# A change to a kernel

A Trainium2 kernel in raw Bass. Each change is traced through the code before it is run; then its result is given, and at the end why.

## The reference

~~~python
import jax, jax.numpy as jnp
from jax import lax
import numpy as np
D_MODEL = 1024
BATCH = 1
SEQ = 1024
DEPTH = 1
DEC_BATCH = 8
DEC_SEQ = 1
PAST_LEN = 4096
PAGE_SIZE = 128
N_HEADS = 8
HEAD_DIM = 64
ATT_DIM = N_HEADS * HEAD_DIM
CONV_DIM = D_MODEL - ATT_DIM
CONV_GROUPS = 8
CONV_WIDTH = 3
Q_BLOCK = 128
EPS = 1e-6
SB_BIAS_INIT = -8.0
PROJ_WIDTHS = (CONV_DIM, CONV_DIM, CONV_DIM, CONV_DIM, ATT_DIM, ATT_DIM, ATT_DIM, ATT_DIM)
PROJ_DIM = 4 * CONV_DIM + 4 * ATT_DIM
kernel_name = "hymba_shortconv_stickbreaking_decode_step"
def _rmsnorm(x, g):
    xf = x.astype(jnp.float32)
    y = xf * lax.rsqrt(jnp.mean(xf * xf, axis=-1, keepdims=True) + EPS)
    return (y * g.astype(jnp.float32)).astype(x.dtype)
def _split_points():
    pts, acc = [], 0
    for w in PROJ_WIDTHS[:-1]:
        acc += w
        pts.append(acc)
    return pts
def _stick_breaking(q, k, v, b_sb, q_pos, k_pos):
    z = jnp.einsum('bqhd,bkhd->bhqk', q, k).astype(jnp.float32) * (HEAD_DIM ** -0.5)
    z = z + b_sb.astype(jnp.float32)[None, :, None, None]
    mask = k_pos[None, :] < q_pos[:, None]
    log_keep = jnp.where(mask, jax.nn.log_sigmoid(-z), 0.0)
    after = lax.cumsum(log_keep, axis=3, reverse=True) - log_keep
    a = jnp.where(mask, jnp.exp(jax.nn.log_sigmoid(z) + after), 0.0)
    return jnp.einsum('bhqk,bkhd->bqhd', a.astype(v.dtype), v)
def _prompt_attend(q, k, v, b_sb):
    B, S, H, Dh = q.shape
    nb = S // Q_BLOCK
    qb = q.reshape(B, nb, Q_BLOCK, H, Dh).transpose(1, 0, 2, 3, 4)
    k_pos = jnp.arange(S, dtype=jnp.int32)
    def block(args):
        q_blk, i = args
        q_pos = i * Q_BLOCK + jnp.arange(Q_BLOCK, dtype=jnp.int32)
        return _stick_breaking(q_blk, k, v, b_sb, q_pos, k_pos)
    o = lax.map(block, (qb, jnp.arange(nb, dtype=jnp.int32)))
    return o.transpose(1, 0, 2, 3, 4).reshape(B, S, H, Dh)
def _sample_attend(q, k, v, b_sb, pool_k, pool_v, page_table):
    Bd, L, H, Dh = q.shape
    past = page_table.shape[1] * pool_k.shape[1]
    past_k = pool_k[page_table].reshape(Bd, past, H, Dh)
    past_v = pool_v[page_table].reshape(Bd, past, H, Dh)
    kk = jnp.concatenate([past_k, k], axis=1)
    vv = jnp.concatenate([past_v, v], axis=1)
    q_pos = past + jnp.arange(L, dtype=jnp.int32)
    k_pos = jnp.arange(past + L, dtype=jnp.int32)
    return _stick_breaking(q, kk, vv, b_sb, q_pos, k_pos)
def _mixer_layer(x, c, conv_prev, attend, w_ada, b_ada, g_pre, w_in, conv_w,
                 g_conv, b_sb, g_attn, w_out, g_post):
    Bsz, L, _ = x.shape
    shift, scale, gate = jnp.split(jax.nn.silu(c) @ w_ada + b_ada, 3, axis=-1)
    h = _rmsnorm(x, g_pre) * (1 + scale[:, None]) + shift[:, None]
    p = h @ w_in
    hc, bc, cc, gc, q, k, v, ga = jnp.split(p, _split_points(), axis=-1)
    u = cc * hc
    u_pad = jnp.concatenate([conv_prev.astype(u.dtype), u], axis=1)
    conv_y = sum(conv_w[i] * u_pad[:, i:i + L] for i in range(CONV_WIDTH))
    new_conv = u_pad[:, L:]
    ya = _rmsnorm(bc * conv_y, g_conv) * jax.nn.silu(gc)
    q = q.reshape(Bsz, L, N_HEADS, HEAD_DIM)
    k = k.reshape(Bsz, L, N_HEADS, HEAD_DIM)
    v = v.reshape(Bsz, L, N_HEADS, HEAD_DIM)
    o = attend(q, k, v, b_sb).reshape(Bsz, L, ATT_DIM)
    yb = _rmsnorm(o, g_attn) * jax.nn.silu(ga)
    m = jnp.concatenate([ya, yb], axis=-1) @ w_out
    y = x + gate[:, None] * _rmsnorm(m, g_post)
    return y, k, v, new_conv
def setup_inputs(seed: int = 0) -> dict:
    key = jax.random.key(seed)
    ks = jax.random.split(key, 20)
    n_pages = PAST_LEN // PAGE_SIZE
    n_used = DEC_BATCH * n_pages
    n_pool = n_used + max(1, n_used // 4)
    f32 = jnp.float32
    D = D_MODEL
    page_table = jax.random.permutation(ks[0], n_pool)[:n_used].reshape(DEC_BATCH, n_pages).astype(jnp.int32)
    return {
        "x_prompt": jax.random.normal(ks[1], (BATCH, SEQ, D), f32),
        "x_sample": jax.random.normal(ks[2], (DEC_BATCH, DEC_SEQ, D), f32),
        "c_prompt": jax.random.normal(ks[3], (BATCH, D), f32),
        "c_sample": jax.random.normal(ks[4], (DEC_BATCH, D), f32),
        "cache_k": jax.random.normal(ks[5], (DEPTH, n_pool, PAGE_SIZE, N_HEADS, HEAD_DIM), f32),
        "cache_v": jax.random.normal(ks[6], (DEPTH, n_pool, PAGE_SIZE, N_HEADS, HEAD_DIM), f32),
        "state_conv": jax.random.normal(ks[7], (DEPTH, DEC_BATCH, CONV_WIDTH - 1, CONV_DIM), f32),
        "page_table": page_table,
        "w_ada": jax.random.normal(ks[8], (DEPTH, D, 3 * D), f32) * (0.5 * D ** -0.5),
        "b_ada": jax.random.normal(ks[9], (DEPTH, 3 * D), f32) * 0.02,
        "g_pre": 1.0 + 0.01 * jax.random.normal(ks[10], (DEPTH, D), f32),
        "w_in": jax.random.normal(ks[11], (DEPTH, D, PROJ_DIM), f32) * D ** -0.5,
        "conv_w": jax.random.normal(ks[12], (DEPTH, CONV_WIDTH, CONV_DIM), f32) * CONV_WIDTH ** -0.5,
        "g_conv": 1.0 + 0.01 * jax.random.normal(ks[13], (DEPTH, CONV_DIM), f32),
        "b_sb": SB_BIAS_INIT + 0.1 * jax.random.normal(ks[17], (DEPTH, N_HEADS), f32),
        "g_attn": 1.0 + 0.01 * jax.random.normal(ks[14], (DEPTH, ATT_DIM), f32),
        "w_out": jax.random.normal(ks[15], (DEPTH, CONV_DIM + ATT_DIM, D), f32) * (CONV_DIM + ATT_DIM) ** -0.5,
        "g_post": 1.0 + 0.01 * jax.random.normal(ks[16], (DEPTH, D), f32),
    }
def reference(x_prompt, x_sample, c_prompt, c_sample, cache_k, cache_v, state_conv,
              page_table, w_ada, b_ada, g_pre, w_in, conv_w, g_conv, b_sb, g_attn, w_out, g_post):
    xp, xs = x_prompt, x_sample
    kp_l, vp_l, cp_l, ks_l, vs_l, cs_l = [], [], [], [], [], []
    for l in range(DEPTH):
        weights = (w_ada[l], b_ada[l], g_pre[l], w_in[l], conv_w[l], g_conv[l],
                   b_sb[l], g_attn[l], w_out[l], g_post[l])
        conv0 = jnp.zeros((xp.shape[0], CONV_WIDTH - 1, CONV_DIM), xp.dtype)
        xp, kp, vp, cp = _mixer_layer(xp, c_prompt, conv0, _prompt_attend, *weights)
        pool_k, pool_v = cache_k[l], cache_v[l]
        attend_s = lambda q, k, v, b, pk=pool_k, pv=pool_v: _sample_attend(q, k, v, b, pk, pv, page_table)
        xs, ksn, vsn, csn = _mixer_layer(xs, c_sample, state_conv[l], attend_s, *weights)
        kp_l.append(kp); vp_l.append(vp); cp_l.append(cp)
        ks_l.append(ksn); vs_l.append(vsn); cs_l.append(csn)
    return (xp, xs, jnp.stack(kp_l), jnp.stack(vp_l), jnp.stack(cp_l),
            jnp.stack(ks_l), jnp.stack(vs_l), jnp.stack(cs_l))
_drawn_inputs = setup_inputs
def setup_inputs(seed=0):
    import zlib
    import numpy as np
    out = dict(_drawn_inputs(seed))
    spreads = {}
    factors = {'g_pre': 4.568, 'g_conv': 8.0, 'b_sb': 7.991, 'g_attn': 8.0, 'g_post': 8.0}
    for name, (base, spread) in spreads.items():
        noise = np.random.default_rng([zlib.crc32(name.encode()), seed]).standard_normal(out[name].shape)
        drawn = base * np.exp(spread * noise) if base else spread * noise
        out[name] = __import__('jax').numpy.asarray(drawn.astype(out[name].dtype))
    for name, factor in factors.items():
        out[name] = (out[name] * factor).astype(out[name].dtype)
    return out
~~~

## The kernel

This version passes the check below. Parts that the changes do not touch are left out, as marked.

~~~python
from contextlib import ExitStack
import concourse.bass as bass
from concourse import mybir
F32 = mybir.dt.float32
BF16 = mybir.dt.bfloat16
I32 = mybir.dt.int32
ALU = mybir.AluOpType
ACT = mybir.ActivationFunctionType
AX_X = mybir.AxisListType.X
P = 128
D = 1024
KT = D // P
SEQ = 1024
TT = SEQ // P
NB = 8
NT = SEQ + NB
NTP = SEQ + 32
CH = NT // 3
HALF = 512
GROUPS = HALF // P
HD = 64
NH = 8
QC = 512
PAGES = 32
NPAIR = PAGES // 2
EPS = 1e-6
CLAMP = 40.0
# ... lines 28 to 31 left out
Q_, K_, V_, GC_, GA_, HC_, CC_, BC_ = range(8)
PART = [4, 5, 6, 3, 7, 0, 2, 1]
PJ = 24
# ... lines 35 to 52 left out
def stick_breaking_mixer(nc, x_prompt, x_sample, c_prompt, c_sample, cache_k, cache_v, state_conv,
# ... lines 54 to 57 left out
    with ctx:
# ... lines 59 to 61 left out
        def sem(name):
            return ctx.enter_context(nc.semaphore(name))
        hT = sb("hT", [P, KT, NTP])
        xy = sb("xy", [P, TT, D])
        ring = sb("ring", [P, 8192])
        wsl = sb("wsl", [P, 4, KT, P])
        qz = sb("qz", [P, 2, SEQ])
        kT = sb("kT", [P, NT])
        vN = sb("vN", [P, TT, P])
        gcb = sb("gcb", [P, NT])
        gab = sb("gab", [P, NT])
        hcb = sb("hcb", [P, NT])
        ub = sb("ub", [P, 2 + NT])
        bcb = sb("bcb", [P, NT])
        tmp = sb("tmp", [P, NT])
        oT = sb("oT", [P, SEQ])
        ssa = sb("ssa", [P, SEQ])
# ... lines 79 to 87 left out
        zb = sb("zb", [P, NH * PAGES])
# ... lines 89 to 99 left out
        e32 = sb("e32", [P, 32])
# ... lines 101 to 107 left out
        gp = sb("gp", [P, D])
        rows = sb("rows", [64, D])
        pages = sb("pages", [1, NB * PAGES], I32)
        stT = sb("stT", [P, GROUPS, NB, 2])
        mods = sb("mods", [P, 2 * KT, 9])
# ... lines 113 to 117 left out
        ada_slot = [ring[:, 4096 * i:4096 * (i + 1)].rearrange("p (k c) -> p k c", k=KT) for i in range(2)]
        yT = xy
        kN = oT[:, :].rearrange("p (t c) -> p t c", t=TT)
        qsel = om
        gps = rows[0:NB, :]
# ... lines 123 to 129 stand in the diff
        v_full = [sem(f"v_full{i}") for i in range(4)]; v_used = sem("v_used")
        pool_const = sem("pool_const"); dve_const = sem("dve_const")
        c_w = sem("c_w"); c_act = sem("c_act"); c_silu = sem("c_silu")
# ... lines 133 to 136 left out
        xT_act = sem("xT_act"); xT_dve = sem("xT_dve"); xT_sdve = sem("xT_sdve")
        ada_ps = sem("ada_ps"); ada_copied = sem("ada_copied")
        mod_ps = sem("mod_ps"); h_ready = sem("h_ready")
        qs_ps = sem("qs_ps"); qs_copied = sem("qs_copied")
        gate_ps = sem("gate_ps"); gate_copied = sem("gate_copied")
        step_dve = sem("step_dve")
        pj_full = sem("pj_full"); pj_free = sem("pj_free")
# ... lines 144 to 148 left out
        a_ready = sem("a_ready"); pv_done = sem("pv_done")
        o_free = sem("o_free")
        prod_ready = sem("prod_ready"); red_done = sem("red_done")
# ... lines 152 to 158 stand in the diff
        kout = sem("kout"); vout = sem("vout"); out_done = sem("out_done")
        wo_full = sem("wo_full"); xr_full = [sem(f"xr_full{i}") for i in range(4)]
        e_w = sem("e_w"); e_exp = sem("e_exp"); e_dve = sem("e_dve"); e_ysT = sem("e_ysT")
# ... lines 162 to 165 left out
        y_out = [sem(f"y_out{i}") for i in range(2)]
        xs = bcb[0:NB, 0:D]
        cnat = gcb[0:9, 0:D]
        cwk = gab[0:9, 0:D]
# ... lines 170 to 176 stand in the diff
            return (gcb if t % 2 else gab)[:, 0:D]
        def mm_(t):
            return (hcb if t % 2 else bcb)[:, 0:D]
        def yo(t):
            return (ub if t % 2 else oT)[:, 0:D]
        def tmp_s(b, k):
# ... lines 183 to 189 stand in the diff
                with eng.Fori(1, GROUPS - 1) as g:
                    body(g, False, False)
                body(GROUPS - 1, False, True)
            else:
                with eng.Fori(1, GROUPS) as g:
                    body(g, False, False)
        block = ctx.enter_context(nc.Block())
        @block.sync
# ... lines 198 to 205 stand in the diff
            sp_e.dma_start(parN[R_GP:R_GP + 8, :],
                           g_pre.rearrange("a (r c) -> (a r) c", c=P)).then_inc(small_in, 16)
            sp_e.dma_start(parN[R_CW:R_CW + 12, :],
                           conv_w.rearrange("a w (r c) -> (a w r) c", c=P)).then_inc(small_in, 16)
            sp_e.dma_start(parN[R_GC:R_GC + 4, :],
                           g_conv.rearrange("a (r c) -> (a r) c", c=P)).then_inc(small_in, 16)
            sp_e.dma_start(parN[R_GA:R_GA + 4, :],
# ... lines 213 to 249 stand in the diff
                                           min_val=0, max_val=cache_k.shape[1] - 1)
                    src = cache[0][bass.ds(page, 1)].rearrange("a p h d -> (a p) (h d)")
                    sp_e.dma_start(dst[:, j, :], src).then_inc(full, 16)
            def load_v(seq, first_q, rr):
                load_pair(vring[:, rr % 4], cache_v, seq, 2 * rr, v_full[rr % 4])
            def body(g, first, last):
                for t in range(SLOTS):
# ... lines 257 to 263 stand in the diff
                            q = 32 * g - 16 * parity + rr
                            if not (first and rr < 4):
                                sp_e.wait_ge(v_used, q - 3)
                            load_v(seq, q, rr)
                    for slot, gg, s in ((3, 0, V_), (4, 0, GC_), (6, 0, GA_), (9, 0, HC_), (11, 0, CC_),
                                        (17, 0, BC_), (23, 1, Q_), (29, 1, K_)):
                        if slot == t and not (first and slot < 6) and not (last and gg):
                            sp_e.wait_ge(pj_full, PJ * (g + gg) + 3 * (s - 3))
                            load_w(g + gg, s)
                    if t == 12:
                        sp_e.wait_ge(pj_free, PJ * g + 8)
                        sp_e.dma_start(v_prompt.rearrange("a b (t p) (g h) d -> g (a b) p t (h d)", p=P, g=GROUPS)[
                            bass.ds(g, 1)].rearrange("a b p t c -> (a b p) t c"), vN[:, :, :]).then_inc(vout, 16)
                    if t == 13:
                        sp_e.wait_ge(ms_free, MS * g + M_KN1 + 1)
                        sp_e.dma_start(k_prompt.rearrange("a b (t p) (g h) d -> g (a b) p t (h d)", p=P, g=GROUPS)[
                            bass.ds(g, 1)].rearrange("a b p t c -> (a b p) t c"), kN[:, :, :]).then_inc(kout, 16)
            run_groups(sp_e, body, last_differs=True)
            for rr in range(NPAIR):
                sp_e.wait_ge(v_used, 32 * GROUPS - 16 + rr - 3)
                load_v(NB - 1, 32 * GROUPS - 16 + rr, rr)
            sp_e.wait_ge(pj_full, PJ * GROUPS)
            sp_e.dma_start(hT[:, :, 0:D], w_out.rearrange("a (k p) n -> p (a k) n", p=P)).then_inc(wo_full, 16)
            sp_e.wait_ge(prod_ready, 32 * GROUPS)
# ... lines 288 to 296 left out
            sp_e.wait_ge(ms_free, MS * GROUPS)
            sp_e.wait_ge(pj_free, PJ * GROUPS)
# ... lines 299 to 312 left out
            sp_e.wait_ge(kout, 16 * GROUPS)
            sp_e.wait_ge(vout, 16 * GROUPS)
# ... lines 315 to 317 left out
        def _(pool):
# ... lines 319 to 335 left out
            def body(g, first, last):
                for t in range(SLOTS):
# ... lines 338 to 340 left out
                    if not (first and t < 2):
                        pool.wait_ge(red_done, 32 * g + t - 1)
                    pool.tensor_tensor(
                        prod[:, t % 2].rearrange("p (j c) -> p j c", j=2), kring[:, t % 4],
                        qb[:, t // 16].unsqueeze(1).to_broadcast([P, 2, HALF]), ALU.mult).then_inc(prod_ready, 1)
# ... lines 346 to 353 left out
                                   half[0:n, 0:1], ALU.pow).then_inc(m_rstd, 1)
        @block.scalar
        def _(act):
# ... lines 357 to 369 stand in the diff
                if t >= 2:
# ... lines 371 to 376 stand in the diff
                run(hT[:, n // 2, 0:HALF], ps[:, n % 4, :], ACT.Copy, xT_act)
            for n in range(4):
                act.wait_ge(ada_ps, n + 1)
# ... lines 380 to 388 stand in the diff
                if m < 3:
                    n = CH if m < 2 else SEQ - 2 * CH
                    cols = slice(CH * m, CH * m + n)
                    nc.scalar.activation(qz[0:HD, 0, cols], src[0:HD, 0:n], ACT.Copy, scale=HD ** -0.5)
                    run(qz[HD:P, 1, cols], src[HD:P, 0:n], ACT.Copy, pj_free, scale=HD ** -0.5)
                elif m < 6:
                    run(kT[:, CH * (m - 3):CH * (m - 2)], src[:, 0:CH], ACT.Copy, pj_free)
                elif m < 8:
                    if m == 6 and not first:
                        act.wait_ge(vout, 16 * g)
                    run(vN[:, 4 * (m - 6):4 * (m - 5), :], src.rearrange("p (t c) -> p t c", t=4), ACT.Copy, pj_free)
                elif m == 8:
                    run(vS[:, bass.ds(g * P, P)], src[0:NB, 0:P], ACT.Copy, pj_free)
                else:
                    s, c = (m - 9) // 3, (m - 9) % 3
                    buf, off = ((gcb, 0), (gab, 0), (hcb, 0), (ub, 2), (bcb, 0))[s]
                    if m == 9 and not first:
# ... lines 406 to 418 stand in the diff
                act.wait_ge(d_exp, 2 * g + k + 1)
                run(zx[:, :], zx[:, :], ACT.Ln, d_ln, bias=1.0)
            def decode_a(g, k, first):
                act.wait_ge(d_t, 2 * g + k + 1)
                if not (first and k == 0):
                    act.wait_ge(v_used, 32 * g - 16 + 16 * k + 16)
                run(apad[:, 0:NH, :], zb[:, :].rearrange("p (h r) -> p h r", h=NH), ACT.Exp, d_a)
            def body(g, first, last):
                act.preload_act_table_set(ACT_SET)
                for t in range(SLOTS + 1):
                    u = t - 8
                    if 0 <= u < NU:
                        lo, z = first_col(u), zc[:, u % 2, first_col(u):QC]
                        act.wait_ge(zc_ready, NU * g + u + 1)
                        run(z, z, ACT.Exp, exp_done)
                        act.wait_ge(exp_done, NU * g + u + 1)
                        run(z, z, ACT.Ln, ln_done, bias=1.0)
                    if 1 <= u <= NU:
# ... lines 437 to 439 left out
                        if not (first and v < 2):
                            act.wait_ge(pv_done, NU * g + v - 1)
                        run(av[:, v % 2, lo:QC], ps[:, Z + v % 3, lo:QC], ACT.Exp, a_ready,
                            bias=bsb[:, bass.ds(2 * g + head, 1)])
                    if t < 8:
                        evac(g, first, t)
                        if t == 7:
# ... lines 447 to 452 stand in the diff
                        decode_ln(g, 0)
                        silu_end(g, 0)
                    if t == 17:
                        decode_a(g, 0, first)
# ... lines 457 to 461 left out
                evac(g, first, 21)
                evac(g, first, 22)
                evac(g, first, 23)
                decode_a(g, 1, first)
                act.wait_ge(ob_ready, g + 1)
                run(tmp[:, 0:SEQ], oT[:, :], ACT.Square, sq_done)
                act.wait_ge(bconv_ready, g + 1)
                run(gab[:, 0:SEQ], hcb[:, 0:SEQ], ACT.Square, sq_done)
# ... lines 470 to 487 left out
        def _(v):
            links = [0]
            def link(ins, base=None):
                links[0] += 1
                ins.then_inc(step_dve, 1)
                v.wait_ge(step_dve, links[0] if base is None else base + links[0])
# ... lines 494 to 496 left out
            v.memset(cT, 0.0).then_inc(dve_const, 1)
            v.memset(hT[:, :, SEQ:NTP], 0.0).then_inc(dve_const, 1)
            v.memset(ub[:, 0:2], 0.0).then_inc(dve_const, 1)
# ... lines 500 to 504 left out
            v.memset(keep[:, :, 0:1], 0.0).then_inc(dve_const, 1)
            v.wait_ge(pool_const, POOL_CONSTS)
# ... lines 507 to 517 stand in the diff
            v.wait_ge(par_full, 1)
            v.tensor_copy(par[:, :], ps[:, DB, 0:NPAR]).then_inc(par_copied, 1)
            v.tensor_copy(stT[:, :, :, :], ps[:, DB, 64:64 + 64].rearrange("p (g b w) -> p g b w", g=GROUPS, b=NB))\
                .then_inc(par_copied, 1)
            v.wait_ge(ssq, TT + 1)
            v.tensor_scalar(ss[:, 0:TT], ss[:, 0:TT], 1.0 / D, EPS, ALU.mult, ALU.add).then_inc(var_ready, 1)
            v.tensor_scalar(ss[0:NB, TT:TT + 1], ss[0:NB, TT:TT + 1], 1.0 / D, EPS, ALU.mult, ALU.add)\
                .then_inc(var_ready, 1)
            v.wait_ge(rstd_ready, 2)
            for t in range(TT):
                v.tensor_scalar(xy[:, t, :], xy[:, t, :], rs[:, t:t + 1], None, ALU.mult).then_inc(x_scaled, 1)
            v.tensor_scalar(xs, xs, rs[0:NB, TT:TT + 1], None, ALU.mult).then_inc(x_scaled, 1)
            for n in range(1, 2 * KT, 2):
                v.wait_ge(xT_full, n + 1)
                v.tensor_copy(hT[:, n // 2, HALF:SEQ], ps[:, n % 4, :]).then_inc(xT_dve, 1)
            v.wait_ge(xT_full, 2 * KT + 1)
            v.tensor_copy(hT[:, :, SEQ:NT], ps[:, MB, 128:128 + NB * KT].rearrange("p (k b) -> p k b", k=KT))\
                .then_inc(xT_sdve, 1)
            v.wait_ge(mod_ps, 1)
            mps = ps[:, MB, 256:256 + 9 * 2 * KT].rearrange("p (k c) -> p k c", c=9)
            link(v.tensor_tensor(mods[:, :, :], mps, par[:, R_BA:R_BA + 16].unsqueeze(2).to_broadcast([P, 16, 9]), ALU.add))
            link(v.tensor_scalar(mods[:, KT:, :], mods[:, KT:, :], 1.0, None, ALU.add))
            link(v.tensor_tensor(mods[:, KT:, :], mods[:, KT:, :],
                                 par[:, R_GP:R_GP + 8].unsqueeze(2).to_broadcast([P, KT, 9]), ALU.mult))
            v.wait_ge(xT_act, KT)
            v.wait_ge(xT_sdve, 1)
            link(v.tensor_tensor(hT[:, :, SEQ:NT], hT[:, :, SEQ:NT], mods[:, KT:, 1:9], ALU.mult))
            v.tensor_tensor(hT[:, :, SEQ:NT], hT[:, :, SEQ:NT], mods[:, 0:KT, 1:9], ALU.add).then_inc(h_ready, 1)
# ... lines 546 to 561 stand in the diff
                v.tensor_scalar(qsel[:, :], qsP[:, :], e32[:, bass.ds(2 * g + k, 1)], None, ALU.mult)\
                    .then_inc(qsel_ready, 1)
            def seq_q_copy(g, k):
                v.wait_ge(ms_full, MS * g + (M_QB1 if k else M_QB0) + 1)
                v.tensor_copy(qb[:, k, :], ps[:, MB, :]).then_inc(ms_free, 1)
            def body(g, first, last):
                links[0] = 0
                base = PRO + g * LINKS
                def lk(ins):
                    link(ins, base)
                def decode_scores(k):
                    lk(v.tensor_tensor(zb[:, :].rearrange("p (h r) -> p h r", h=NH), zd[:, k],
                                       bsb[:, :].unsqueeze(2).to_broadcast([P, NH, PAGES]), ALU.add))
                    v.tensor_scalar(zx[:, :], zb[:, :], CLAMP, None, ALU.min).then_inc(d_zx, 1)
                def decode_softplus(k):
                    v.wait_ge(d_ln, 2 * g + k + 1)
                    v.tensor_tensor(spd[:, :], zb[:, :], zx[:, :], ALU.max).then_inc(d_sp, 1)
                def decode_log_weights(k):
# ... lines 580 to 584 left out
                    ins = v.tensor_tensor(zb[:, :], ps[:, MB, 0:256], zb[:, :], ALU.add)
                    ins.then_inc(ms_free, 1)
                    v.wait_ge(ms_free, MS * g + (M_CUM1 if k else M_CUM0) + 1)
                    v.tensor_tensor(zb[:, :], zb[:, :], tsc[:, :], ALU.add).then_inc(d_t, 1)
                def own_heads(parity):
                    seq = 2 * g - parity
                    v.wait_ge(v_used, NPAIR * (seq + 1))
                    v.tensor_tensor(om[:, :].rearrange("p (h d) -> p h d", h=NH),
                                    ps[:, DB, :].rearrange("p (h d) -> p h d", h=NH),
                                    e32[:, 0:NH].unsqueeze(2).to_broadcast([P, NH, HD]), ALU.mult).then_inc(d_om, 1)
                def own_heads_copy(parity):
                    seq = 2 * g - parity
                    v.wait_ge(d_oT, seq + 1)
                    v.tensor_copy(osT[:, :, bass.ds(seq, 1)], ps[:, DB, 0:GROUPS].unsqueeze(2)).then_inc(d_free, 1)
                seq_q(g, 0)
                seq_q_copy(g, 0)
                for t in range(SLOTS):
# ... lines 602 to 605 left out
                    if u >= 0:
# ... lines 607 to 609 left out
                        v.tensor_scalar(zc[:, u % 2, lo:QC], ps[:, Z + u % 3, lo:QC], bsb[:, bass.ds(2 * g + h, 1)],
                                        CLAMP, ALU.add, ALU.min).then_inc(zc_ready, 1)
                    v.wait_ge(prod_ready, 32 * g + t + 1)
                    r = 2 * (t % 16)
                    v.tensor_reduce(zd[:, t // 16, :, r:r + 2],
                                    prod[:, t % 2].rearrange("p (j h d) -> p h j d", j=2, h=NH), AX_X, ALU.add)\
                        .then_inc(red_done, 1)
                    if u >= 0:
                        v.wait_ge(ln_done, NU * g + u + 1)
                        v.scalar_tensor_tensor(sp[:, u % 2, lo:QC], ps[:, Z + u % 3, lo:QC],
                                               bsb[:, bass.ds(2 * g + h, 1)], zc[:, u % 2, lo:QC],
# ... lines 621 to 626 stand in the diff
                                      ps[:, MB, :].rearrange("p (t c) -> p t c", t=4)).then_inc(ms_free, 1)
                    if t == 10:
                        v.wait_ge(ms_full, MS * g + M_KNS + 1)
                        v.tensor_copy(kS[:, bass.ds(g * P, P)], ps[0:NB, MB, 0:P]).then_inc(ms_free, 1)
                    if t == 11:
# ... lines 632 to 641 stand in the diff
                        decode_softplus(0)
                        if not first:
                            own_heads(1)
                    if t == 17:
                        if not first:
# ... lines 647 to 654 left out
                v.wait_ge(pj_free, PJ * g + 21)
                lk(v.tensor_tensor(ub[:, 2:2 + NT], ub[:, 2:2 + NT], hcb[:, :], ALU.mult))
                decode_softplus(1)
                tap = lambda w: par[:, bass.ds(R_CW + 4 * w + g, 1)]
# ... lines 659 to 670 left out
                v.wait_ge(pj_free, PJ * g + 24)
                v.tensor_copy(samp[:, 1, bass.ds(g, 1), :].rearrange("p a s -> p (a s)"), bcb[:, SEQ:NT])
                v.tensor_tensor(hcb[:, 0:SEQ], hcb[:, 0:SEQ], bcb[:, 0:SEQ], ALU.mult).then_inc(bconv_ready, 1)
                v.wait_ge(bconv_ready, g + 1)
                v.scalar_tensor_tensor(yT[:, bass.ds(g, 1), :].rearrange("p a s -> p (a s)"), hcb[:, 0:SEQ],
                                       par[:, bass.ds(R_GC + g, 1)], gcb[:, 0:SEQ], ALU.mult, ALU.mult)
                v.wait_ge(sq_done, 2 * g + 1)
                v.tensor_tensor(ssb[:, :], ssb[:, :], tmp[:, 0:SEQ], ALU.add)
                v.wait_ge(sq_done, 2 * g + 2)
                v.tensor_tensor(ssa[:, :], ssa[:, :], gab[:, 0:SEQ], ALU.add).then_inc(group_done, 1)
                v.wait_ge(group_done, g + 1)
                assert links[0] == LINKS, links
            def add_later(g, u):
# ... lines 684 to 689 left out
                if fresh:
                    ins = v.tensor_copy(later[:, h, lo:lo + P], sp[:, u % 2, lo:lo + P])
                if lo + fresh < QC:
# ... lines 693 to 707 stand in the diff
                    v.wait_ge(kout, 16 * (g + 1))
                v.tensor_copy(oT[:, QC * c:QC * (c + 1)], ps[:, OB, :]).then_inc(o_free if c == 0 else ob_ready, 1)
                if c == 1:
# ... lines 711 to 713 left out
            v.tensor_tensor(om[:, :].rearrange("p (h d) -> p h d", h=NH), ps[:, DB, :].rearrange("p (h d) -> p h d", h=NH),
                            e32[:, 0:NH].unsqueeze(2).to_broadcast([P, NH, HD]), ALU.mult).then_inc(d_om, 1)
            v.wait_ge(d_oT, NB)
            links[0] = 0
            base = PRO + GROUPS * LINKS
            def lk(ins):
                link(ins, base)
            v.tensor_copy(osT[:, :, NB - 1:NB], ps[:, DB, 0:GROUPS].unsqueeze(2)).then_inc(d_free, 1)
            v.wait_ge(d_free, NB)
            blk = lambda k: tmp[:, 32 * k:32 * k + 32].rearrange("p (g b) -> p g b", g=GROUPS)
            chan = lambda row: par[:, row:row + GROUPS].unsqueeze(2).to_broadcast([P, GROUPS, NB])
# ... lines 725 to 734 left out
            v.tensor_tensor(blk(6), blk(4), samp[:, 2], ALU.mult).then_inc(e_ysT, 1)
            v.tensor_tensor(blk(7), blk(5), samp[:, 3], ALU.mult).then_inc(e_ysT, 1)
            v.wait_ge(conv_ps, 1)
            lk(v.tensor_copy(om[0:NB, :], ps[0:NB, MB, :]))
            v.tensor_copy(qb[0:2, 0, :], ps[0:2, DB, :]).then_inc(conv_sb, 1)
            v.wait_ge(ss_ps, 1)
            lk(v.tensor_scalar(ss[:, 0:16], ps[:, OB, 0:16], 1.0 / HALF, EPS, ALU.mult, ALU.add))
            v.tensor_scalar(ss[0:NB, 16:18], ps[0:NB, OB, 16:18], 1.0 / HALF, EPS, ALU.mult, ALU.add).then_inc(ss_var, 1)
            v.wait_ge(ss_rstd, 2)
            for t in range(TT + 1):
# ... lines 745 to 754 left out
                v.tensor_scalar(ss[0:n, 20 + t % 2:21 + t % 2], ss[0:n, 24 + t % 2:25 + t % 2], 1.0 / D, EPS,
                                ALU.mult, ALU.add).then_inc(m_var, 1)
# ... lines 757 to 763 left out
                ins = v.tensor_tensor(yo(t)[0:n], yo(t)[0:n], kring[0:n, t % 4].rearrange("p j c -> p (j c)"), ALU.add)
                ins.then_inc(y_ready, 1)
        @block.tensor
        def _(pe):
            def mm(out, l, r, start, stop):
                return nc.tensor.matmul(out, l, r, start=start, stop=stop, skip_group_check=True)
# ... lines 770 to 774 left out
            pe.wait_ge(small_in, 16 * N_SMALL)
# ... lines 776 to 781 left out
            def strips(bank, lhs, slot, n):
                pe.wait_ge(ada_full[n % 2], 16 * (n // 2 + 1))
                for k in range(KT):
                    j = k % 4
                    last = mm(ps[32 * j:32 * j + 32, bank, :], lhs(k), ada_slot[n % 2][:, k, :], k < 4, k >= 4)
                return last
            def ada(n, chunk):
                if n >= 2:
                    pe.wait_ge(ada_copied, n - 1)
                strips(PJB + n % 2, lambda k: cT[:, k, :], n % 2, chunk).then_inc(ada_ps, 1)
# ... lines 792 to 794 left out
            for n in range(2 * KT):
                if n >= 4:
                    pe.wait_ge(xT_dve if n % 2 else xT_act, (n - 4) // 2 + 1)
                for j in range(4):
                    last = nc.tensor.transpose(ps[:, n % 4, P * j:P * (j + 1)],
                                               xy[:, 4 * (n % 2) + j, P * (n // 2):P * (n // 2 + 1)], ident[:, :])
                last.then_inc(xT_full, 1)
            for k in range(KT):
                last = nc.tensor.transpose(ps[:, MB, P + NB * k:P + NB * (k + 1)], xs[:, P * k:P * (k + 1)],
                                           ident[0:NB, 0:NB])
            last.then_inc(xT_full, 1)
            ada(2, 2)
            ada(3, 3)
            pe.wait_ge(ada_copied, 4)
            pe.wait_ge(xT_sdve, 1)
            for k in range(2 * KT):
                last = mm(ps[:, MB, 256 + 9 * k:265 + 9 * k], ada_cols(P * k, P), e32[:, 0:9], True, True)
            last.then_inc(mod_ps, 1)
# ... lines 813 to 832 stand in the diff
                        if chunk == 0:
                            pe.wait_ge(w_full[part % 4], 16 * (2 * g + part // 4 + 1))
                        if not (first and m < 2):
                            pe.wait_ge(pj_free, PJ * g + m - 1)
                    for k in ks:
                        last = mm(ps[:, PJB + m % 2, 0:CH], wsl[:, part % 4, k, :], hT[:, k, CH * chunk:CH * (chunk + 1)],
                                  k == 0, k == KT - 1)
                    if ks[-1] == KT - 1:
                        last.then_inc(pj_full, 1)
                def values(m):
                    pe.wait_ge(pj_free, PJ * g + m - 1)
                    if m == 6:
                        pe.wait_ge(w_full[V_], 16 * (2 * g + 1))
                    if m < 8:
                        for j in range(4):
                            for k in range(KT):
# ... lines 849 to 858 left out
                def spread_q(k):
                    misc_ready(M_QB1 if k else M_QB0)
                    pe.wait_ge(qsel_ready, 2 * g + k + 1)
                    mm(ps[:, MB, :], ones[:, :], qsel[:, :], True, True).then_inc(ms_full, 1)
                def cumulate(k):
# ... lines 864 to 866 left out
                    mm(ps[:, MB, 256:512], nones[:, :], spd[:, :], True, True).then_inc(ms_full, 1)
# ... lines 868 to 876 left out
                def scores(u):
                    c, i, h = UNITS[u]
                    lo = first_col(u)
                    if u == 0:
                        pe.wait_ge(pj_free, PJ * g + 6)
# ... lines 882 to 888 left out
                def suffix(u):
# ... lines 890 to 896 left out
                    mm(ps[:, Z + u % 3, lo:QC], ntri[:, :], sp[:, u % 2, lo:QC], False, True).then_inc(c_full, 1)
                def outputs(u):
# ... lines 899 to 901 left out
                    if u == 0:
                        pe.wait_ge(pj_free, PJ * g + 8)
# ... lines 904 to 909 left out
                def key_rows(n):
                    misc_ready(M_KN0 + n)
                    if n < 2:
                        for j in range(4):
                            last = nc.tensor.transpose(ps[:, MB, P * j:P * (j + 1)],
                                                       kT[:, P * (4 * n + j):P * (4 * n + j + 1)], ident[:, :])
                    else:
                        last = nc.tensor.transpose(ps[0:NB, MB, 0:P], kT[:, SEQ:NT], ident[:, :])
                    last.then_inc(ms_full, 1)
                for t in range(8):
                    if t < 3:
                        project(t, Q_, t)
                    elif t < 6:
                        project(t, K_, t - 3)
                    else:
# ... lines 925 to 930 stand in the diff
                    u = t - 8
                    if u < NU:
                        scores(u)
                        m = 9 + u // 2
                        ks = range(0, 4) if u % 2 == 0 else range(4, 8)
                        part, chunk = GC_ + (m - 9) // 3, (m - 9) % 3
                        project(m, part, chunk, ks[0:2])
# ... lines 938 to 943 left out
                    if u < NU:
                        project(m, part, chunk, ks[2:4])
                    if u >= 2:
# ... lines 947 to 952 stand in the diff
                        own_heads_T(1)
                    page_values(t)
# ... lines 955 to 957 left out
            def value_pair(seq, q, rr, done_before):
# ... lines 959 to 963 left out
                for j in range(2):
                    r = 2 * rr + j
                    strip = 32 * (r % 4)
                    last = mm(ps[strip:strip + 32, DB, :], apad[:, :, r], vring[:, rr % 4, j, :], r < 4, r >= PAGES - 4)
# ... lines 968 to 979 left out
            pe.wait_ge(group_done, GROUPS)
            pe.wait_ge(ms_free, MS * GROUPS)
# ... lines 982 to 987 left out
            pe.wait_ge(ob_ready, GROUPS)
# ... lines 989 to 1036 left out
~~~

## The check

Each version is built for the chip and then run in the instruction-level simulator with its race detector on. The run must end, and the outputs must be finite and agree with the reference within bounds. A version can fail by a data race, a semaphore race, a deadlock, NaN or inf, wrong values, a read of memory that it has not written, or a refusal by the build. The simulator fills memory that was never written with NaN and refuses most reads of bytes that still belong to an earlier tile.

## Change 1, to the kernel above

~~~diff
--- before.py
+++ after.py
@@ -123,7 +123,7 @@
         kS, vS = rows[32:32 + NB, 0:HALF], rows[32:32 + NB, HALF:D]
         ps = ctx.enter_context(nc.psum_tensor("ps", [P, 8, HALF], F32))
         Z, OB, PJB, DB, MB = 0, 3, 4, 6, 7
-        small_in = sem("small_in"); x_in = [sem(f"x_in{i}") for i in range(2)]
+        small_in = sem("small_in"); c_in = sem("c_in"); gate_in = sem("gate_in"); gate_step = sem("gate_step"); silu_done = sem("silu_done"); ssa_zero = sem("ssa_zero"); x_in = [sem(f"x_in{i}") for i in range(2)]
         ada_full = [sem(f"ada_full{i}") for i in range(2)];
         w_full = [sem(f"w_full{i}") for i in range(4)]
         k_full = [sem(f"k_full{i}") for i in range(4)]
@@ -152,7 +152,7 @@
         d_zx = sem("d_zx"); d_exp = sem("d_exp"); d_ln = sem("d_ln"); d_sp = sem("d_sp")
         d_t = sem("d_t"); d_a = sem("d_a")
         d_om = sem("d_om"); d_oT = sem("d_oT"); d_free = sem("d_free")
-        sw_ready = sem("sw_ready"); s_exp = sem("s_exp"); s_ln = sem("s_ln"); s_max = sem("s_max")
+        s_abs = sem("s_abs"); s_exp = sem("s_exp"); s_ln = sem("s_ln"); s_min = sem("s_min")
         s_sig = sem("s_sig")
         ob_ready = sem("ob_ready"); bconv_ready = sem("bconv_ready"); sq_done = sem("sq_done")
         group_done = sem("group_done")
@@ -170,7 +170,7 @@
         parN = qb[0:NPAR, 0, 0:P]
         stN = qb[0:2 * NB, 1, :].rearrange("p (r c) -> p r c", c=P)
         cT = vN[:, 0:2, :].rearrange("p a (k c) -> p (a k) c", k=4)
-        bb = oT[:, :]
+        bb = ub[:, 2:2 + D]
         adaA = prod[:, :, :].rearrange("p a b -> p (a b)")
         adaB = ssa[:, :]
         def ma(t):
@@ -183,7 +183,7 @@
             return tmp[:, 192 + 32 * b + 8 * k:200 + 32 * b + 8 * k]
         def ada_cols(lo, n):
             return adaA[:, lo:lo + n] if lo < 2048 else adaB[:, lo - 2048:lo - 2048 + n]
-        N_SMALL = 13
+        N_SMALL = 9
         def run_groups(eng, body, last_differs=False):
             body(0, True, False)
             if last_differs:
@@ -198,8 +198,21 @@
         def _(sp_e):
             def bcast(ap, n):
                 return ap.to_broadcast([P, n])
-            sp_e.dma_start(cnat[0:1, :], c_prompt).then_inc(small_in, 16)
-            sp_e.dma_start(cnat[1:9, :], c_sample).then_inc(small_in, 16)
+            ada_v = w_ada.rearrange("a (k p) (n c) -> n p (a k) c", p=P, c=HALF)
+            w_v = w_in.rearrange("a (k p) (s g c) -> s g p (a k) c", p=P, s=8, g=GROUPS)
+            x_v = x_prompt.rearrange("b (h t p) d -> h p (b t) d", p=P, h=2)
+            def load_w(g, s):
+                src = w_v[PART[s]][bass.ds(g, 1)].rearrange("a p k c -> (a p) k c")
+                sp_e.dma_start(wsl[:, s % 4, :, :], src).then_inc(w_full[s % 4], 16)
+            ADA_FREE = {2: 1, 3: 2, 4: 3, 5: 4, 7: 5}
+            def load_ada(n, src):
+                if n >= 2:
+                    sp_e.wait_ge(ada_ps, ADA_FREE[n])
+                sp_e.dma_start(ada_slot[n % 2], src).then_inc(ada_full[n % 2], 16)
+            sp_e.dma_start(cnat[0:1, :], c_prompt).then_inc(c_in, 16)
+            sp_e.dma_start(cnat[1:9, :], c_sample).then_inc(c_in, 16)
+            sp_e.dma_start(xy[:, 0:4, :], x_v[0]).then_inc(x_in[0], 16)
+            load_ada(0, ada_v[0])
             sp_e.dma_start(xs, x_sample.rearrange("b l d -> (b l) d")).then_inc(small_in, 16)
             sp_e.dma_start(parN[R_BA:R_BA + 16, :],
                            b_ada[:, 0:2048].rearrange("a (r c) -> (a r) c", c=P)).then_inc(small_in, 16)
@@ -213,37 +226,22 @@
                            g_attn.rearrange("a (r c) -> (a r) c", c=P)).then_inc(small_in, 16)
             sp_e.dma_start(stN, state_conv.rearrange("a b w (r c) -> (a b w) r c", c=P)).then_inc(small_in, 16)
             sp_e.dma_start(bsb[:, :], bcast(b_sb, NH)).then_inc(small_in, 16)
-            sp_e.dma_start(gp[:, :], bcast(g_post, D)).then_inc(small_in, 16)
-            sp_e.dma_start(bb, bcast(b_ada[:, 2048:3072], D)).then_inc(small_in, 16)
             sp_e.dma_start(pages[:, :], page_table.rearrange("(a b) n -> a (b n)", a=1)).then_inc(small_in, 16)
             sp_e.dma_start(conv_sample[0, :, 0, :], state_conv[0, :, 1, :]).then_inc(out_done, 16)
-            ada_v = w_ada.rearrange("a (k p) (n c) -> n p (a k) c", p=P, c=HALF)
-            w_v = w_in.rearrange("a (k p) (s g c) -> s g p (a k) c", p=P, s=8, g=GROUPS)
-            x_v = x_prompt.rearrange("b (h t p) d -> h p (b t) d", p=P, h=2)
-            def load_w(g, s):
-                src = w_v[PART[s]][bass.ds(g, 1)].rearrange("a p k c -> (a p) k c")
-                sp_e.dma_start(wsl[:, s % 4, :, :], src).then_inc(w_full[s % 4], 16)
-            def load_ada(n, src):
-                if 2 <= n < 6:
-                    sp_e.wait_ge(ada_ps, n - 1)
-                elif n == 6:
-                    sp_e.wait_ge(qs_ps, 1)
-                sp_e.dma_start(ada_slot[n % 2], src).then_inc(ada_full[n % 2], 16)
-            sp_e.dma_start(xy[:, 0:4, :], x_v[0]).then_inc(x_in[0], 16)
-            load_ada(0, ada_v[0])
             sp_e.dma_start(xy[:, 4:8, :], x_v[1]).then_inc(x_in[1], 16)
             load_ada(1, ada_v[1])
+            load_ada(2, ada_v[2])
+            load_ada(3, ada_v[3])
+            load_ada(4, w_in[0, :, 2048:2560].rearrange("(k p) c -> p k c", p=P))
             load_w(0, 0)
             load_w(0, 1)
-            load_ada(2, ada_v[2])
-            load_ada(3, ada_v[3])
+            sp_e.dma_start(gp[:, :], bcast(g_post, D)).then_inc(gate_in, 16)
+            sp_e.dma_start(bb, bcast(b_ada[:, 2048:3072], D)).then_inc(gate_in, 16)
             load_w(0, 2)
             load_w(0, 3)
-            load_ada(4, w_in[0, :, 2048:2560].rearrange("(k p) c -> p k c", p=P))
             load_ada(5, ada_v[4])
-            load_ada(6, ada_v[5])
             sp_e.wait_ge(small_in, 16 * N_SMALL)
-            sp_e.wait_ge(ada_ps, 6)
+            sp_e.wait_ge(qs_ps, 1)
             def load_pair(dst, cache, seq, r, full):
                 for j in range(2):
                     page = sp_e.value_load(pages[0:1, bass.ds(seq * PAGES + (PAGES - 1 - r - j), 1)],
@@ -257,7 +255,11 @@
                     if not (first and t < 4):
                         sp_e.wait_ge(prod_ready, 32 * g + t - 3)
                     load_pair(kring[:, t % 4], cache_k, 2 * g + t // 16, 2 * (t % 16), k_full[t % 4])
+                    if first and t == 5:
+                        load_ada(7, ada_v[5])
                     parity, prs = pairs_of(t)
+                    if first and t == 18:
+                        sp_e.wait_ge(ada_ps, 6)
                     if not (first and parity == 1):
                         for rr in prs:
                             seq = 2 * g - parity
@@ -357,13 +359,14 @@
             def run(out, in_, func, done, **kw):
                 nc.scalar.activation(out, in_, func, **kw).then_inc(done, 1)
             act.preload_act_table_set(ACT_SET)
-            act.wait_ge(small_in, 16 * N_SMALL)
+            act.wait_ge(c_in, 32)
+            run(cwk, cnat, ACT.Abs, c_act)
+            act.wait_ge(c_act, 1)
+            run(cwk, cwk, ACT.Exp, c_act, scale=-1.0)
+            act.wait_ge(c_act, 2)
+            run(cwk, cwk, ACT.Ln, c_act, bias=1.0)
             act.wait_ge(c_w, 1)
             run(cwk, cwk, ACT.Exp, c_act)
-            act.wait_ge(c_act, 1)
-            run(cwk, cwk, ACT.Ln, c_act, bias=1.0)
-            act.wait_ge(c_w, 2)
-            run(cwk, cwk, ACT.Exp, c_act, scale=-1.0)
             for t in range(TT):
                 if t % 4 == 0:
                     act.wait_ge(x_in[t // 4], 16)
@@ -371,6 +374,7 @@
                     act.wait_ge(ssq, t - 1)
                 run((tmp if t % 2 else hcb)[:, 0:D], xy[:, t, :], ACT.Square, ssq, accum_out=ss[:, t:t + 1])
             act.wait_ge(ssq, TT)
+            act.wait_ge(small_in, 16 * N_SMALL)
             run(tmp[0:NB, 0:D], xs, ACT.Square, ssq, accum_out=ss[0:NB, TT:TT + 1])
             for n in range(0, 2 * KT, 2):
                 act.wait_ge(xT_full, n + 1)
@@ -380,9 +384,9 @@
                 run(ada_cols(HALF * n, HALF), ps[:, PJB + n % 2, :], ACT.Copy, ada_copied)
             act.wait_ge(qs_ps, 1)
             run(qsP[:, :], ps[:, DB, :], ACT.Copy, qs_copied, scale=HD ** -0.5)
-            for n in range(4, 6):
-                act.wait_ge(ada_ps, n + 1)
-                run(ada_cols(HALF * n, HALF), ps[:, PJB + n % 2, :], ACT.Copy, ada_copied)
+            def gate_strips(n):
+                act.wait_ge(ada_ps, 5 + n)
+                run(ada_cols(HALF * (4 + n), HALF), ps[:, DB, :], ACT.Copy, ada_copied)
             def evac(g, first, m):
                 act.wait_ge(pj_full, PJ * g + m + 1)
                 src = ps[:, PJB + m % 2, :]
@@ -406,13 +410,17 @@
                         act.wait_ge(group_done, g)
                     run(buf[:, off + CH * c:off + CH * (c + 1)], src[:, 0:CH], ACT.Copy, pj_free)
             def silu_mid(g, k):
-                act.wait_ge(sw_ready, 2 * g + k + 1)
-                run(tmp[:, :], tmp[:, :], ACT.Exp, s_exp)
+                act.wait_ge(pj_free, PJ * g + (15 if k else 12))
+                if k:
+                    act.wait_ge(silu_done, 2 * g + 1)
+                run(tmp[:, :], (gab if k else gcb)[:, :], ACT.Abs, s_abs)
+                act.wait_ge(s_abs, 2 * g + k + 1)
+                run(tmp[:, :], tmp[:, :], ACT.Exp, s_exp, scale=-1.0)
                 act.wait_ge(s_exp, 2 * g + k + 1)
                 run(tmp[:, :], tmp[:, :], ACT.Ln, s_ln, bias=1.0)
             def silu_end(g, k):
-                act.wait_ge(s_max, 2 * g + k + 1)
-                run(tmp[:, :], tmp[:, :], ACT.Exp, s_sig, scale=-1.0)
+                act.wait_ge(s_min, 2 * g + k + 1)
+                run(tmp[:, :], tmp[:, :], ACT.Exp, s_sig)
             def decode_ln(g, k):
                 act.wait_ge(d_zx, 2 * g + k + 1)
                 run(zx[:, :], zx[:, :], ACT.Exp, d_exp)
@@ -447,6 +455,8 @@
                             evac(g, first, 8)
                     elif t < SLOTS and u % 2 == 1:
                         evac(g, first, 9 + u // 2)
+                    if first and t in (4, 10):
+                        gate_strips(t // 10)
                     if t == 15:
                         silu_mid(g, 0)
                     if t == 16:
@@ -507,11 +517,9 @@
             v.tensor_reduce(e32[:, :], ident[:, :].rearrange("p (a i) -> p i a", a=4), AX_X, ALU.add)\
                 .then_inc(dve_const, 1)
             v.wait_ge(dve_const, 12)
-            v.wait_ge(small_in, 16 * N_SMALL)
-            v.tensor_scalar(cwk, cnat, -1.0, CLAMP, ALU.mult, ALU.min).then_inc(c_w, 1)
-            v.wait_ge(c_act, 2)
-            v.scalar_tensor_tensor(cwk, cnat, -1.0, cwk, ALU.mult, ALU.max).then_inc(c_w, 1)
             v.wait_ge(c_act, 3)
+            v.scalar_tensor_tensor(cwk, cnat, 0.0, cwk, ALU.min, ALU.subtract).then_inc(c_w, 1)
+            v.wait_ge(c_act, 4)
             v.tensor_tensor(cwk, cnat, cwk, ALU.mult).then_inc(c_silu, 1)
             v.wait_ge(cT_full, 1)
             v.tensor_copy(cT[:, :, 0:9], ps[:, MB, 0:9 * KT].rearrange("p (k c) -> p k c", k=KT)).then_inc(cT_copied, 1)
@@ -546,16 +554,24 @@
             for k in range(KT):
                 v.tensor_scalar(hT[:, k, 0:SEQ], hT[:, k, 0:SEQ], mods[:, KT + k, 0:1], mods[:, k, 0:1],
                                 ALU.mult, ALU.add).then_inc(h_ready, 1)
-            for n in range(2):
+            PRO = links[0]
+            def gates(n):
                 cols = slice(HALF * n, HALF * (n + 1))
-                v.wait_ge(gate_ps, n + 1)
-                link(v.tensor_tensor(gps[:, cols], ps[0:NB, MB, :], bb[0:NB, cols], ALU.add))
-                link(v.tensor_tensor(gps[:, cols], gps[:, cols], gp[0:NB, cols], ALU.mult))
-                link(v.tensor_tensor(bb[:, cols], ps[:, Z, :], bb[:, cols], ALU.add))
-                v.tensor_tensor(gp[:, cols], gp[:, cols], bb[:, cols], ALU.mult).then_inc(gate_copied, 1)
-            v.wait_ge(gate_copied, 2)
-            link(v.memset(ssa[:, :], 0.0))
-            PRO = links[0]
+                gs = 3 * n
+                if n == 0:
+                    v.wait_ge(gate_in, 32)
+                v.wait_ge(gate_ps, 2 * n + 1)
+                v.tensor_tensor(gps[:, cols], ps[0:NB, DB, :], bb[0:NB, cols], ALU.add).then_inc(gate_step, 1)
+                v.wait_ge(gate_step, gs + 1)
+                v.tensor_tensor(gps[:, cols], gps[:, cols], gp[0:NB, cols], ALU.mult).then_inc(gate_step, 1)
+                v.wait_ge(gate_step, gs + 2)
+                v.wait_ge(gate_ps, 2 * n + 2)
+                v.tensor_tensor(bb[:, cols], ps[:, DB, :], bb[:, cols], ALU.add).then_inc(gate_step, 1)
+                v.wait_ge(gate_step, gs + 3)
+                v.tensor_tensor(gp[:, cols], gp[:, cols], bb[:, cols], ALU.mult)
+                if n == 1:
+                    v.memset(ssa[:, :], 0.0).then_inc(ssa_zero, 1)
+                    v.wait_ge(ssa_zero, 1)
             def seq_q(g, k):
                 if k == 0 and isinstance(g, int):
                     v.wait_ge(qs_copied, 1)
@@ -621,6 +637,8 @@
                                                ALU.add, ALU.max).then_inc(sp_ready, 1)
                     if u >= 1:
                         add_later(g, u - 1)
+                    if first and t in (6, 12):
+                        gates(t // 12)
                     if t in (8, 9):
                         v.wait_ge(ms_full, MS * g + M_KN0 + t - 8 + 1)
                         v.tensor_copy(kN[:, 4 * (t - 8):4 * (t - 7), :],
@@ -632,10 +650,8 @@
                         seq_q(g, 1)
                     if t == 13:
                         seq_q_copy(g, 1)
-                    if t in (14, 20):
-                        silu_start(g, gcb if t == 14 else gab, 11 if t == 14 else 14)
                     if t in (15, 21):
-                        silu_max(g, gcb if t == 15 else gab, t == 21)
+                        silu_min(g, gcb if t == 15 else gab, t == 21)
                     if t in (16, 22):
                         silu_mul(g, gcb if t == 16 else gab, t == 22)
                     if t == 16:
@@ -693,15 +709,12 @@
                     ins = v.tensor_tensor(later[:, h, lo + fresh:QC], later[:, h, lo + fresh:QC],
                                           sp[:, u % 2, lo + fresh:QC], ALU.add)
                 ins.then_inc(later_ready, 1)
-            def silu_start(g, x, use):
-                v.wait_ge(pj_free, PJ * g + use + 1)
-                v.tensor_scalar(tmp[:, :], x[:, :], -1.0, CLAMP, ALU.mult, ALU.min).then_inc(sw_ready, 1)
-            def silu_max(g, x, k):
+            def silu_min(g, x, k):
                 v.wait_ge(s_ln, 2 * g + int(k) + 1)
-                v.scalar_tensor_tensor(tmp[:, :], x[:, :], -1.0, tmp[:, :], ALU.mult, ALU.max).then_inc(s_max, 1)
+                v.scalar_tensor_tensor(tmp[:, :], x[:, :], 0.0, tmp[:, :], ALU.min, ALU.subtract).then_inc(s_min, 1)
             def silu_mul(g, x, k):
                 v.wait_ge(s_sig, 2 * g + int(k) + 1)
-                v.tensor_tensor(x[:, :], x[:, :], tmp[:, :], ALU.mult)
+                v.tensor_tensor(x[:, :], x[:, :], tmp[:, :], ALU.mult).then_inc(silu_done, 1)
             def out_copy(g, c):
                 v.wait_ge(pv_done, NU * g + (8 if c == 0 else NU))
                 if c == 0:
@@ -813,20 +826,19 @@
             pe.wait_ge(h_ready, 1)
             pe.wait_ge(par_copied, 2)
             strips(DB, lambda k: hT[:, k, SEQ:NTP], 0, 4).then_inc(qs_ps, 1)
-            for n, chunk in ((4, 5), (5, 6)):
-                ada(n, chunk)
-            for n in range(2):
+            pe.wait_ge(h_ready, KT + 1)
+            pe.wait_ge(qs_copied, 1)
+            pe.wait_ge(ada_copied, 4)
+            def gate_strips(n):
+                if n:
+                    pe.wait_ge(gate_step, 3)
+                strips(DB, lambda k: cT[:, k, :], 1, 5 + 2 * n).then_inc(ada_ps, 1)
+            def gate_sums(n):
                 pe.wait_ge(ada_copied, 5 + n)
-                pe.wait_ge(xT_act, KT)
-                if n:
-                    pe.wait_ge(gate_copied, n)
-                mm(ps[0:NB, MB, :], e32[:, 1:9], ada_cols(2048 + HALF * n, HALF), True, True)
-                mm(ps[:, Z, :], e32[:, 0:1].to_broadcast([P, P]), ada_cols(2048 + HALF * n, HALF), True, True)\
+                mm(ps[0:NB, DB, :], e32[:, 1:9], ada_cols(2048 + HALF * n, HALF), True, True).then_inc(gate_ps, 1)
+                pe.wait_ge(gate_step, 3 * n + 1)
+                mm(ps[:, DB, :], e32[:, 0:1].to_broadcast([P, P]), ada_cols(2048 + HALF * n, HALF), True, True)\
                     .then_inc(gate_ps, 1)
-            pe.wait_ge(gate_copied, 2)
-            pe.wait_ge(h_ready, KT + 1)
-            pe.wait_ge(ada_copied, 6)
-            pe.wait_ge(qs_copied, 1)
             def body(g, first, last_):
                 def project(m, part, chunk, ks=range(KT)):
                     if ks[0] == 0:
@@ -925,6 +937,10 @@
                         values(t)
                     if t == 2:
                         spread_q(0)
+                    if first and t == 4:
+                        gate_strips(0)
+                    if first and t == 6:
+                        gate_sums(0)
                     page_values(t)
                 values(8)
                 for t in range(8, SLOTS + 2):
@@ -947,6 +963,10 @@
                         outputs(u - 2)
                     if t in (8, 9, 10):
                         key_rows(t - 8)
+                    if first and t == 9:
+                        gate_strips(1)
+                    if first and t == 12:
+                        gate_sums(1)
                     if t == 12:
                         spread_q(1)
                     if t == 16 and not first:
~~~

### Trace

1. Hunks, in order.
 - New semaphores: `c_in`, `gate_in`, `gate_step`, `silu_done`, `ssa_zero`, `s_abs`, `s_min`.
 - `bb` moves from `oT` to `ub[:, 2:2 + D]`, and `N_SMALL` goes from 13 to 9.
 - SP reorders its loads. `load_ada(5)` and `load_ada(7)` fill ada slot 1 with chunks 4 and 5. Load 7 is issued in the group loop at t=5, and a wait `ada_ps, 6` is added at t=18.
 - ACT computes the silu of c, and the group silus, through Abs, Exp, Ln, Exp. `gate_strips` runs on ACT at t=4 and t=10.
 - DVE: `gates(0)` runs at t=6 and `gates(1)` at t=12, both in PSUM bank DB. `silu_start` goes, and `silu_min` replaces `silu_max`.
 - PE: the gate strips move into the first group at t=4 and t=9, and the sums to t=6 and t=12, all in DB.

2. Does `small_in` still count right? Four increments leave it: `cnat` twice, now on `c_in`, and `gp` and `bb`, now on `gate_in`. 13 − 4 = 9, and ACT waits `c_in, 32`. The counts close.

3. Is the new silu the same function? `cwk` becomes |c|, then exp(−|c|), then ln(1+exp(−|c|)). DVE forms min(c,0) − cwk, which is log sigmoid(c). ACT's Exp then gives the sigmoid. `c_act` reaches 3 before the DVE operation and 4 before the multiply, so values and order hold. In the groups, `silu_mid` waits `pj_free` 12 or 15, which is after evacuations 9..11 or 12..14. For k=1 it waits `silu_done, 2 * g + 1` before rewriting `tmp`. For a later group's k=0, evacuation 9 has waited `group_done, g`.

4. Do the ada loads and counts agree?
 - Slot 1 receives loads 1, 3, 5, 7. In `strips(DB, lambda k: cT[:, k, :], 1, 5 + 2 * n)` the last argument is 5 or 7, so the waits on `ada_full[1]` are 48 and 64.
 - `ada_ps` reaches 4 after `ada(3, 3)`, 5 after `gate_strips(0)` and 6 after `gate_strips(1)`. Load 5 waits 4 and load 7 waits 5, so the slot is drained first each time.
 - The layout lines of `kring` and `vring` are left out. The waits at `qs_ps, 1` and t=18 fit kring on slot 0 and vring on slot 1.

5. Can the new waits deadlock?
 - PE t=4 issues strips(0). ACT at t=4 waits `ada_ps, 5` and copies, so `ada_copied` becomes 5.
 - PE t=6 waits 5, after `values(6)` has been issued. `gate_ps` becomes 1, then PE waits `gate_step, 1`. DVE t=6 gives that after `prod_ready, 7`.
 - SP's load for t=6 follows its t=5 wait on `ada_ps, 5`, which PE has already given at t=4. No cycle appears there.
 - DVE ends `gates(0)` with `gate_step` 3. PE t=9 waits 3, and strips(1) make `ada_ps` 6. ACT t=10 makes `ada_copied` 6. PE t=12 makes `gate_ps` 3, DVE makes `gate_step` 4, and PE makes `gate_ps` 4. DVE's `gs` is 3, so its waits of 4, 5 and 6 match.
 - Pool's waits before its loop are left out.

6. Is bank DB kept from two engines at once? The Trainium skill's PSUM page says two engines on one bank and quadrant at the same time are an error. The chain is: strips(0), ACT copy (`ada_copied` 5), first sum, DVE read (`gate_step` 1), second sum, DVE read (`gate_step` 3), strips(1). Each handover has a wait. The earlier qs strips are drained by `qs_copied, 1`. `page_values` is partly left out, but its vring loads in the first group come with the t=18 wait or after, as far as the printed lines show.

7. Who else writes `ub` while it holds `bb`? ACT evacuates the cc projection into it at m=18, which is t=27 on ACT. By then ACT has waited on `zc_ready` increments that DVE issues long after `gates(1)`, and DVE is a strict FIFO. `v.memset(ub[:, 0:2], 0.0)` touches other bytes. This closes.

8. Are the strips' other operands still alive when read late?
 - `adaB` is `ssa`. Its memset follows `gate_ps, 4`, after the last sum, so it is alive.
 - `e32` is constant.
 - The stationary operand is `cT = vN[:, 0:2, :].rearrange(...)`, so cT is the first 256 columns of `vN`. This is where the move matters: before the change, every strip on cT ran in the prologue, before `vN` had any values.

9. Who writes `vN`? ACT's `evac` for m=6 runs `run(vN[:, 4 * (m - 6):4 * (m - 5), :], ...)`, that is `vN[:, 0:4, :]`, which covers all of cT. When relative to the strips?
 - strips(0) at PE t=4 precede `values(6)` on PE. Evacuation 6 waits `pj_full, 7`, given by a later matmul, and the Trainium skill's TensorE page says matmuls complete in program order. cT is intact there.
 - strips(1) at PE t=9: at t=8 `project(9, ...)` waits `pj_free, PJ * g + m - 1`, which is 8 with g=0. Evacuations 0..7 are therefore complete, m=6 among them.
 So strips(1) must read value projections instead of silu(c). No printed line restores cT, and the definition stays in the diff as context.

10. Is that a race, or only wrong? The write is ordered before the read by `pj_free` 8, so the detector has nothing to report on those bytes. The bytes are written and finite. The strip results for chunk 5 are sums of v times `w_ada` columns 2560..3071. They reach `ada_cols(2560, 512)`, then `gps[:, 512:1024]` and `bb[:, 512:1024]`, and then half of `gp`. The gate for output columns 512..1023, in prompt and sample rows alike, is unrelated to the reference gate. With `g_post` multiplied by 8 the error in y is of the order of the term itself.

11. Weighing. Counts, PSUM handovers and waits hold in the printed lines, while Pool's unseen waits leave a small doubt. The certain fault on every schedule is the read of `cT` at t=9 after ACT has put v in `vN[:, 0:4, :]`. It is ordered and finite, so the forecast is a run that ends with wrong second halves of both y outputs.

Verdict before the run: it gives wrong values (chance of passing: 3 in 100).

### Result

The version gave wrong values.

~~~text
output 0 (1, 1024, 1024): relative error 5.602e+00 (under 2e-2 is asked for); farthest at (0, 114, 573): 201.97930908203125 for -2.1283698081970215
output 1 (8, 1, 1024): relative error 5.320e+00 (under 2e-2 is asked for); farthest at (4, 0, 519): -104.59339141845703 for 0.22553282976150513
output 2 (1, 1, 1024, 8, 64): relative error 8.407e-07 (under 2e-2 is asked for); farthest at (0, 0, 942, 5, 40): -14.072624206542969 for -14.072657585144043
output 3 (1, 1, 1024, 8, 64): relative error 8.420e-07 (under 2e-2 is asked for); farthest at (0, 0, 189, 4, 13): -16.617013931274414 for -16.616981506347656
output 4 (1, 1, 2, 512): relative error 1.176e-06 (under 2e-2 is asked for); farthest at (0, 0, 1, 280): 129.09197998046875 for 129.09219360351562
output 5 (1, 8, 1, 8, 64): relative error 7.215e-07 (under 2e-2 is asked for); farthest at (0, 4, 0, 0, 38): -10.46876335144043 for -10.468778610229492
output 6 (1, 8, 1, 8, 64): relative error 7.007e-07 (under 2e-2 is asked for); farthest at (0, 4, 0, 5, 56): -17.162132263183594 for -17.16214942932129
output 7 (1, 8, 2, 512): relative error 1.057e-06 (under 2e-2 is asked for); farthest at (0, 1, 1, 161): -147.49185180664062 for -147.49168395996094
~~~

## Trying a fix

Step 9 names the fault: evacuation 6 overwrites `cT` before `gate_strips(1)`. The farthest points, columns 573 (output 0) and 519 (output 1), lie in the half fed by chunk 5. `cT` needs storage that outlives those strips; `oT`, vacated by `bb`, serves if `key_rows(1)` follows them.

~~~diff
--- before.py
+++ after.py
@@ -170,5 +170,5 @@
         parN = qb[0:NPAR, 0, 0:P]
         stN = qb[0:2 * NB, 1, :].rearrange("p (r c) -> p r c", c=P)
-        cT = vN[:, 0:2, :].rearrange("p a (k c) -> p (a k) c", k=4)
+        cT = oT[:, 6 * P:8 * P].rearrange("p (k c) -> p k c", k=KT)
         bb = ub[:, 2:2 + D]
         adaA = prod[:, :, :].rearrange("p a b -> p (a b)")
@@ -962,8 +962,8 @@
                     if u >= 2:
                         outputs(u - 2)
+                    if first and t == 9:
+                        gate_strips(1)
                     if t in (8, 9, 10):
                         key_rows(t - 8)
-                    if first and t == 9:
-                        gate_strips(1)
                     if first and t == 12:
                         gate_sums(1)
~~~

`cT` takes columns 768 to 1023 of `oT`. The t=8 copy into `kN` touches only columns 0 to 511; the t=9 copy waits for `key_rows(1)`, now behind the strips in PE order. No count or allocation changes, and `gate_step` 3 comes from DVE at t=6, so no cycle arises. The risk is a left-out line that uses `oT` early, which is unlikely because the original kept `bb` there throughout the prologue. Chance of passing: 91 in 100.

The patched version passed the check.

The pass confirms the cure: `cT` now survives until both strips have read it, though this was not run on a chip. The move to `oT` and the swap were tested only together, and the forecast guessed at left-out uses of `oT`. Given up: `key_rows(1)` now queues behind strips that wait for `gate_step` 3 and load 7. Putting `gate_strips(1)` before `values(6)` instead would also require moving `gate_sums(0)` ahead.

## Why change 1 failed

The rule is the code's own: an alias lives only until its buffer is overwritten. In the kernel before the change every strips call on `cT` ran in the prologue, before any v existed, so sharing `vN` did no harm. The overwrite is semaphore-ordered, so a chip would compute the wrong gate too (not run).

The trace in hindsight. The forecast was right. Step 9 decided it, and step 10 placed the error in the right columns.

The counts of steps 2, 4 and 5 recount correctly. Steps 5 and 6 left Pool's waits and `page_values` open. The failing run ended with no hang or conflict reported, and the patched version passes with the same schedule apart from `key_rows(1)` going after the second strips. Step 4's ring layout rested on left-out lines.

To carry over. When work moves from a prologue into a loop, list every operand it reads through an alias, and check that the loop does not write the underlying buffer before the moved read; semaphore order that makes the overwrite race-free also makes it certain.
